# A change to a kernel

A Trainium2 kernel in raw Bass. Each change is traced through the code before it is run; then its result is given, and at the end why.

## The inputs

From the reference program:

~~~python
D_MODEL = 2048
BATCH = 1
SEQ = 256
DEPTH = 1
DEC_BATCH = 8
DEC_SEQ = 8
PAST_LEN = 256
PAGE_SIZE = 128
F32 = jnp.float32
N_META = 16
RMS_EPS = 1e-6
M_H = 4
M_DK = 128
M_DV = 256
M_CHUNK = 64
F_BIAS_INIT = 3.0
A_H = 8
A_DH = 128
IDX_H = 16
IDX_D = 64
TOPK_MAX = 256
Q_BLOCK = 128
REL_BUCKETS = 32
REL_MAX_DIST = 128
PEER_H = 8
PEER_DQ = 256
N_KEYS = 128
N_EXPERTS = N_KEYS * N_KEYS
PEER_TOPK = 16
PEER_BLOCK = 128
IN_SPLITS = (M_H * M_DK, M_H * M_DK, M_H * M_DV, M_H * M_DV, M_H, M_H,
             A_H * A_DH, A_H * A_DH, A_H * A_DH, IDX_H * IDX_D, IDX_D, IDX_H)
P_IN = sum(IN_SPLITS)
MIX = M_H * M_DV + A_H * A_DH
kernel_name = 'mlstm_dsa_peer_hybrid_step'
_drawn_inputs = setup_inputs
def setup_inputs(seed: int = 0) -> dict:
    key = jax.random.key(seed)
    ks = jax.random.split(key, 24)
    n_pages = PAST_LEN // PAGE_SIZE
    n_used = DEC_BATCH * n_pages
    n_pool = n_used + max(1, n_used // 4)
    def nrm(k, shape, s):
        return jax.random.normal(k, shape, F32) * s
    page_table = jax.random.permutation(ks[8], n_pool)[:n_used].reshape(DEC_BATCH, n_pages).astype(jnp.int32)
    return {
        'x_prompt': nrm(ks[0], (BATCH, SEQ, D_MODEL), 1.0),
        'x_sample': nrm(ks[1], (DEC_BATCH, DEC_SEQ, D_MODEL), 1.0),
        'cache_k': nrm(ks[2], (DEPTH, n_pool, PAGE_SIZE, A_H, A_DH), 1.0),
        'cache_v': nrm(ks[3], (DEPTH, n_pool, PAGE_SIZE, A_H, A_DH), 1.0),
        'cache_kidx': nrm(ks[4], (DEPTH, n_pool, PAGE_SIZE, IDX_D), 1.0),
        'state_C': nrm(ks[5], (DEPTH, DEC_BATCH, M_H, M_DK, M_DV), 0.1),
        'state_n': nrm(ks[6], (DEPTH, DEC_BATCH, M_H, M_DK), 0.1),
        'state_m': nrm(ks[7], (DEPTH, DEC_BATCH, M_H), 1.0),
        'page_table': page_table,
        'meta_tokens': nrm(ks[9], (N_META, D_MODEL), 1.0),
        'rel_bias': nrm(ks[10], (REL_BUCKETS, A_H), 0.5),
        'final_norm_g': 1.0 + nrm(ks[11], (D_MODEL,), 0.02),
        'norm1_g': 1.0 + nrm(ks[12], (DEPTH, D_MODEL), 0.02),
        'w_in': nrm(ks[13], (DEPTH, D_MODEL, P_IN), D_MODEL ** -0.5),
        'b_i': nrm(ks[14], (DEPTH, M_H), 0.1),
        'b_f': F_BIAS_INIT + nrm(ks[15], (DEPTH, M_H), 0.1),
        'mh_norm_g': 1.0 + nrm(ks[16], (DEPTH, M_H * M_DV), 0.02),
        'w_out': nrm(ks[17], (DEPTH, MIX, D_MODEL), MIX ** -0.5),
        'norm2_g': 1.0 + nrm(ks[18], (DEPTH, D_MODEL), 0.02),
        'peer_wq': nrm(ks[19], (DEPTH, D_MODEL, PEER_H * PEER_DQ), D_MODEL ** -0.5),
        'peer_k1': nrm(ks[20], (DEPTH, PEER_H, N_KEYS, PEER_DQ // 2), (PEER_DQ // 2) ** -0.5),
        'peer_k2': nrm(ks[21], (DEPTH, PEER_H, N_KEYS, PEER_DQ // 2), (PEER_DQ // 2) ** -0.5),
        'peer_u': nrm(ks[22], (DEPTH, N_EXPERTS, D_MODEL), D_MODEL ** -0.5),
        'peer_v': nrm(ks[23], (DEPTH, N_EXPERTS, D_MODEL), PEER_H ** -0.5),
    }
def setup_inputs(seed=0):
    import zlib
    import numpy as np
    out = dict(_drawn_inputs(seed))
    spreads = {}
    factors = {'final_norm_g': 8.423, 'b_f': 8.0, 'mh_norm_g': 3.107, 'norm2_g': 3.274}
    for name, (base, spread) in spreads.items():
        noise = np.random.default_rng([zlib.crc32(name.encode()), seed]).standard_normal(out[name].shape)
        drawn = base * np.exp(spread * noise) if base else spread * noise
        out[name] = __import__('jax').numpy.asarray(drawn.astype(out[name].dtype))
    for name, factor in factors.items():
        out[name] = (out[name] * factor).astype(out[name].dtype)
    return out
~~~

## The kernel

This version passes the check below. Parts that the changes do not touch are left out, as marked.

~~~python
from contextlib import ExitStack
import numpy as np
import concourse.bass as bass
from concourse import mybir
ALU = mybir.AluOpType
ACT = mybir.ActivationFunctionType
F32 = mybir.dt.float32
I32 = mybir.dt.int32
U32 = mybir.dt.uint32
FR = mybir.dt.float32r
AX_X = mybir.AxisListType.X
P = 128
D = 2048
KC = D // P
META, SEQ, SB, ST = 16, 256, 8, 8
TP = META + SEQ
TS = SB * ST
T = TP + TS
N = SEQ + TS
MH, DK, DV = 4, 128, 256
AH, DH = 8, 128
IH, ID = 16, 64
TOPK_P = 64
PAST, PAGE = 256, 128
TOPK_S = (PAST + ST) // 4
KS = PAST + ST
QW = AH * ST // 2
QG = AH // 2 * (QW + ST)
NK = 128
PH, PK = 8, 16
BUCKETS = 32
EPS = 1e-6
NEG = -1.0e30
GONE = -3.0e38
C_MQ, C_MK, C_MV, C_MO = 0, 512, 1024, 2048
C_IG, C_FG = 3072, 3076
C_AQ, C_AK, C_AV, C_IQ, C_IK, C_IW = 3080, 4104, 5128, 6152, 7176, 7240
J_MQ, J_MK, J_MV, J_MO, J_AQ, J_AK, J_AV, J_IQ = 0, 4, 8, 16, 24, 32, 40, 48
NJ = 56
TILES = NJ + 2
SLOTS = [*range(J_IQ, J_IQ + 8), *range(J_IQ)]
IX_FIRST = 18
NO_META = {*range(J_MQ, J_MQ + 4), *range(J_MO, J_MO + 8), *range(J_AQ, J_AQ + 8), *range(J_IQ, J_IQ + 8)}
NAT = [(0, 128), (128, 128), (256, 16), (TP, TS)]
XTILES = [(0, 128), (128, 128), (256, 80)]
NTILES = [(0, 128), (128, 128), (256, 64)]
BTW = 400
# ... lines 48 to 53 stand in the diff
HSTEPS = 6
POINTS_B = 2 * KC + 3 + 4 + 2 * KC + 1 + 8
LD = 256
SMALL_LOADS = 11
SM_W = (128, 80)
SM = 208
def bucket_of(rel):
    rel = np.maximum(rel, 0)
    half = BUCKETS // 2
    nf = np.maximum(rel, 1).astype(np.float32)
    scale = np.float32(np.log(128 / half))
    large = half + (np.log(nf / np.float32(half)).astype(np.float32) / scale * np.float32(BUCKETS - half)).astype(np.int32)
    return np.where(rel < half, rel, np.minimum(large, BUCKETS - 1))
def constants():
    p = np.arange(P)
    out = {}
    out["ident"] = np.eye(P)
    out["ones"] = np.ones((P, P))
    out["iota"] = np.tile(np.arange(P), (P, 1))
    s = np.arange(TP)
    out["causal_p"] = np.stack([np.where(s[None] <= META + 128 * i + p[:, None], 0, NEG) for i in range(2)], 1).reshape(P, -1)
    t = META + np.arange(SEQ)
    out["decay_p"] = np.stack([np.where(c + p[:, None] <= t[None], 0, NEG) for c, _ in NAT[:3]], 1).reshape(P, -1)
    r = np.arange(TS)
    same = r[:, None] // ST == r[None] // ST
    out["decay_s"] = np.where(same & (r[:, None] <= r[None]), 0, NEG)
    ks = np.arange(KS)
    out["causal_s"] = np.where(ks[None] <= PAST + (r % ST)[:, None], 0, NEG)
    out["head_row"] = (np.arange(MH)[:, None, None] == np.arange(MH)[None, :, None]).repeat(P, 2).reshape(MH, -1)
    out["spread_h"] = np.arange(IH)[:, None] == (p // ST)[None]
    out["same_t"] = (p % ST)[:, None] == np.tile(np.arange(ST), SB)[None]
    ht = np.arange(AH * ST)
    out["pick_b"] = ((r // ST)[:, None, None] == np.arange(SB)[None, :, None]) & ((r % ST)[:, None, None] == (ht % ST)[None, None])
    out["pick_b"] = out["pick_b"].reshape(TS, -1)
    out["flip"] = np.eye(P)[::-1]
    out["flip_t"] = np.kron(np.eye(AH), np.eye(ST)[::-1])
    out["bucket_hot"] = np.arange(BUCKETS)[:, None] == bucket_of(271 - np.arange(RW))[None]
    at, packed, col = {}, [], 0
    for name, a in out.items():
        at[name] = (col, a.shape)
        packed.append(np.pad(a.astype(np.float32), ((0, P - a.shape[0]), (0, 0))))
        col += a.shape[1]
    return at, np.concatenate(packed, 1)
def plan_jobs():
    jobs = []
    for i in range(3):
        jobs += [("x", i, q) for q in range(KC // 4)]
    early = [(key, n % 8) for n, key in enumerate(jobs)] + [(("gcols",), 4), (("bias", 0), 5), (("bias", 1), 6)] + [(("bt", h), 4 + h % 4) for h in range(AH)]
    early += [(("wcol",), 4)] + [(("ix", *divmod(k, IH)), 4 + (k + 1) % 4) for k in range(2 * IH)]
    jobs = [("natki",)]
    jobs += [("nat", i, q) for i in range(4) for q in range(7)]
    jobs += [("cols",), ("n0",), ("bs",)]
    for h in range(MH):
# ... lines 107 to 112 left out
    jobs += [("nout",)]
    for i in range(2):
        jobs += [("wrep",)] if i else []
        for h in range(AH + 3):
            jobs += [("aL", i, h)] if h < AH else []
            jobs += [("sI", h)] if h < SB and i else []
            jobs += [("aP", i, h - 2)] if 2 <= h < AH + 2 else []
            jobs += [("sScore",)] if h == AH and i else []
            jobs += [("aO", i, h - 3)] if h >= 3 else []
    jobs = early + [(key, n % 8) for n, key in enumerate(jobs)]
    lane = 0
    for q in range(SB + 2):
        for key, at_ in (("sL", q), ("sP", q - 1)):
            if 0 <= at_ < SB:
                jobs.append(((key, at_), lane % 6))
                lane += 1
    jobs.append((("sQ",), lane % 6))
    jobs += [(("sO",), 6), (("sT2",), 5)]
    query_jobs = lambda t: [(("qt", t, 0), 0), (("qt", t, 1), 1), (("pS", t, 0), 2), (("qt", t, 2), 3), (("pS", t, 1), 0),
                            (("qt", t, 3), 1), (("pS", t, 2), 2), (("pS", t, 3), 3)]
    pair_jobs = lambda key: [((key, t, 2 * f + d), 2 * (t - 1) + d) for f in range(2) for t in (1, 2) for d in range(2)]
    jobs += [(("wo", 0, d), d) for d in range(4)] + [(("xt", 0, q), 4 + q) for q in range(4)]
    jobs += [(("wq", 0, 0), 0), (("wq", 0, 1), 1), (("qt", 0, 0), 4), (("pS", 0, 0), 6), (("qt", 0, 1), 5), (("wq", 0, 2), 2), (("wq", 0, 3), 3),
             (("pS", 0, 1), 7), (("qt", 0, 2), 0), (("qt", 0, 3), 1), (("pS", 0, 2), 2), (("pS", 0, 3), 3)]
    jobs += pair_jobs("wo") + [(("xt", t, q), q) for t in (1, 2) for q in range(4)]
    jobs += pair_jobs("wq") + query_jobs(1) + query_jobs(2)
    order, home, turn, used = {}, {}, {}, [0] * 8
    for n, (key, b) in enumerate(jobs):
        order[key], home[key], turn[key] = n, b, used[b]
        used[b] += 1
    return order, home, turn
def build(nc, a, o, consts, const_at):
    JOB, HOME, TURN = plan_jobs()
    ctx = ExitStack()
    base = 16512
    def at(name, offset, shape, dt=F32):
        return nc.alloc_sbuf_tensor_at(name, shape, dt, offset=base + offset, align_bytes=4)
    def sem(name):
        return ctx.enter_context(nc.semaphore(name))
    UV_DR = a["peer_uv"]
    ROUNDS = [PH * PK, PH * PK, PH * PK // 2]
    FIRST = [0, PH * PK, 2 * PH * PK]
    TOTAL = sum(ROUNDS)
    COLS = [P, P, TS]
    def tile_of(r):
        t = 0 if r < FIRST[1] else 1 if r < FIRST[2] else 2
        return t, r - FIRST[t]
    def rounds_by(point):
        return min(point, POINTS_B) * 3 // 2 + max(0, point - POINTS_B)
    def full_read(eng, n):
        part, k = n // KC, n % KC
        if k == KC - 1:
# ... lines 165 to 189 stand in the diff
        sp.wait_ge(S["iqz_done"], 1)
        full_rows(a["w_out"][0], 0, range(3))
        xp, xs = a["x_prompt"][0], a["x_sample"].rearrange("b t d -> (b t) d")
        yp, ys = o["y_prompt"][0], o["y_sample"].rearrange("b t d -> (b t) d")
        take(sp, ("sP", SB - 1))
        full_rows(a["w_out"][0], 0, range(3, KC // 2))
        evacuated(sp, ("sT2",))
        sp.dma_start(h1[0][:], xp[0:P]).then_inc(S["xr_in"], 16)
        full_rows(a["w_out"][0], 0, range(KC // 2, KC))
        broadcast(g2, a["norm2_g"][0], "g2_in")
        full_rows(a["peer_wq"][0], 1, range(KC // 2))
        sp.dma_start(kT12[:], a["keys"].rearrange("d (n k) -> d n k", n=2 * PH)).then_inc(S["keys_in"], 16)
        full_rows(a["peer_wq"][0], 1, range(KC // 2, KC))
        take(sp, ("wq", 0, 3))
# ... lines 204 to 212 stand in the diff
        for d in range(4):
            part = slice(512 * d, 512 * d + 512)
            sp.wait_ge(S["y_done"], 3 + d)
            out(ys[:, part], h1[2][0:TS, part])
    def tail_tensor(pe, open_bank, close, flip):
        def add_rows(r):
            t, j = tile_of(r)
            w = COLS[t]
            if j == 0:
                if t == 0:
                    banks_idle(pe, ("pS", 0, 3), range(4, 8))
                elif t == 1:
                    banks_idle(pe, ("pS", 2, 3), range(4))
                elif t == 2:
                    pe.wait_ge(S["y_done"], 1)
                for d in range(4):
                    pe.matmul(accs[t][d][0:w, :], ident[:, 0:w], h1[t][:, 512 * d:512 * d + 512], start=True, stop=False, skip_group_check=True)
            pe.wait_ge(S["diag_done"], r + 1)
            pe.wait_ge(row_in[r % NG], 16 * (r // NG + 1))
            for d in range(4):
                mm = pe.matmul(accs[t][d][0:w, :], diag[r % ND][:, 0:w], rows_in[r % NG][:, D + 512 * d:D + 512 * d + 512],
                               start=False, stop=(j == ROUNDS[t] - 1), skip_group_check=True)
            mm.then_inc(S["acc_done"], 1)
        def sample_turn():
            b = open_bank(("sT2",))
            evacuated(pe, ("sO",))
            for c in range(AH // 2):
                mm = flip(b[:, c * P:(c + 1) * P], outS[:, c * DH:(c + 1) * DH], P)
            close(mm)
        def query(t, q, what):
            b = open_bank((what, t, q))
            evacuated(pe, (("wq" if what == "qt" else "qt"), t, q))
            for n in range(4):
                part = slice((4 * q + n) * P, (4 * q + n + 1) * P)
                if what == "qt":
                    mm = flip(b[:, n * P:(n + 1) * P], qqn[t][:, part], P)
                else:
                    mm = pe.matmul(b[:, n * P:(n + 1) * P], x2T[t][:, 4 * q + n, :], kT12[:, 4 * q + n, :], start=True, stop=True)
            close(mm)
        def first_query(k):
            if k == KC - 4:
                query(0, 0, "qt")
            elif k == KC - 3:
                pe.wait_ge(S["keys_in"], 16)
                query(0, 0, "pS")
            elif k == KC - 2:
                query(0, 1, "qt")
        def product(part, lhs, beside):
            key = ("wo", "wq")[part % 2]
            if part < 2:
                outs = [open_bank((key, 0, d)) for d in range(4)]
                if part == 0:
                    pe.wait_ge(S["lhs_lo"], 1)
                def cell(k, d):
                    n = KC * part + k
                    pe.wait_ge(S["wk_lo"], n + 1)
                    cols = slice(512 * d, 512 * d + 512)
                    pe.matmul(outs[d][:], lh[:, k, :], wfh[n % NH][:, cols], start=(k == 0), stop=False)
                    pe.matmul(outs[d][:], ll[:, k, :], wfh[n % NH][:, cols], start=False, stop=False)
                    mm = pe.matmul(outs[d][:], lh[:, k, :], wfl[n % NF][:, cols], start=False, stop=(k == KC - 1))
                    if k == KC - 1:
                        close(mm)
                    elif d == 3:
                        mm.then_inc(S["wk_used"], 1)
                for k in range(KC - 4):
                    if part and k % 4 == 0:
                        evacuated(pe, ("xt", 0, k // 4))
                    for d in range(4):
                        cell(k, d)
                    if k == 0 and part == 0:
                        sample_turn()
                if part:
                    evacuated(pe, ("xt", 0, 3))
                for d in range(2):
                    for k in range(KC - 4, KC - 1):
                        cell(k, d)
                for d in range(2):
                    cell(KC - 1, d)
                for k in range(KC - 4, KC):
                    for d in (2, 3):
                        cell(k, d)
                    if part and k < KC - 1:
                        beside(k)
                return
# ... lines 297 to 310 stand in the diff
            tiles = ((0,), (1, 2))[g]
            if g:
                pe.wait_ge(S["mix_dup"], 1)
            product(2 * g, (mixB, mix2), beside)
            for _ in range(3):
                beside()
            for t in tiles:
                for q in range(4):
                    b = open_bank(("xt", t, q))
                    pe.wait_ge(S["x2n_done"], 4 * t + q + 1)
                    for n in range(4):
                        mm = flip(b[:, n * P:(n + 1) * P], x2n[t][:, (4 * q + n) * P:(4 * q + n + 1) * P], P)
                    close(mm)
                    if q % 2:
                        beside()
            if g == 0:
                product(1, (), first_query)
                for q, what in ((1, "pS"), (2, "qt"), (3, "qt"), (2, "pS"), (3, "pS")):
                    query(0, q, what)
                return
            evacuated(pe, ("xt", tiles[-1], 3))
            product(2 * g + 1, [x2T[t] for t in tiles], beside)
            beside()
            for t in tiles:
                for q, what in ((0, "qt"), (1, "qt"), (0, "pS"), (2, "qt"), (1, "pS"), (3, "qt"), (2, "pS"), (3, "pS")):
                    query(t, q, what)
                    if what == "pS":
                        beside()
        project(0, lambda: None)
        point, done = [0], [0]
        def beside():
            point[0] += 1
            while done[0] < rounds_by(point[0]) - 1:
                add_rows(done[0])
                done[0] += 1
        project(1, beside)
        while done[0] < TOTAL:
            add_rows(done[0])
            done[0] += 1
    def weight_high(act, n):
# ... lines 351 to 360 stand in the diff
            nc.scalar.activation(gate[t][:, h, :], gate[t][:, h, :], ACT.Exp, accum_out=gsum[t][:, h:h + 1]).then_inc(S["gate_exp"], 1)
        def row_squares(t):
            w = COLS[t]
            act.wait_ge(S["acc_done"], FIRST[t] + ROUNDS[t])
            for d in range(4):
                ins = nc.scalar.activation(h1[t][0:w, 512 * d:512 * d + 512], accs[t][d][0:w, :], ACT.Square, accum_out=ssq[0:w, d:d + 1])
            ins.then_inc(S["sums_sq"], 1)
        def row_root(t):
            w = COLS[t]
            act.wait_ge(S["sums_ms"], t + 1)
            nc.scalar.activation(ssq[0:w, 0:1], ssq[0:w, 0:1], ACT.Sqrt).then_inc(S["sums_rms"], 1)
        def one_gelu(r):
            t, j = tile_of(r)
            act.wait_ge(S["dot_done"], r + 1)
            nc.scalar.activation(dots[t % 2][:, j:j + 1], dots[t % 2][:, j:j + 1], ACT.Gelu).then_inc(S["gelu_done"], 1)
            if t and j == 0:
                row_squares(t - 1)
            if t and j == 1:
                row_root(t - 1)
        def evacuate(key, dst):
            b = take(act, key)
            give(nc.scalar.copy(dst, b[:] if len(dst.shape) == 2 else b[:].rearrange("p (n w) -> p n w", n=4)), key)
        def project(g, beside):
            tiles = ((0,), (1, 2))[g]
            def squares_of(t, d):
                evacuated(act, ("wo", t, d))
                part = slice(512 * d, 512 * d + 512)
                return nc.scalar.activation(x2n[t][:, part], h1[t][:, part], ACT.Square, accum_out=nst[t][:, d:d + 1])
            if g == 0:
                for n in range(3, KC):
                    weight_high(act, n)
                nc.scalar.activation(nst[0][:, 6:7], ident[:, 0:1], ACT.Sqrt)
                for d in range(2):
                    squares_of(0, d)
                for n in range(KC, KC + 2):
                    weight_high(act, n)
                for d in range(2, 4):
                    ins = squares_of(0, d)
                ins.then_inc(S["norm_sq"], 1)
            else:
# ... lines 401 to 406 stand in the diff
                ins.then_inc(S["norm_sq"], 1)
            beside()
            act.wait_ge(S["norm_ms"], g + 1)
            for t in tiles:
                ins = nc.scalar.activation(nst[t][:, 4:5], nst[t][:, 4:5], ACT.Sqrt)
            ins.then_inc(S["norm_rms"], 1)
            beside()
            beside()
            for t in tiles:
                for q in range(4):
                    if g:
                        evacuate(("xt", t, q), x2T[t][:, 4 * q:4 * q + 4, :])
                    else:
                        b = take(act, ("xt", 0, q))
                        nc.scalar.copy(lh[:, 4 * q:4 * q + 4, :], b[:].rearrange("p (n w) -> p n w", n=4)).then_inc(S["lhs_hi"], 1)
                    if q % 2:
                        beside()
            if g == 0:
                for n in range(KC + 2, 2 * KC):
                    weight_high(act, n)
                for q, what in ((0, "wq"), (1, "wq"), (0, "qt"), (0, "pS"), (1, "qt"), (2, "wq"), (3, "wq"),
                                (1, "pS"), (2, "qt"), (3, "qt"), (2, "pS"), (3, "pS")):
                    if what == "wq":
                        evacuate((what, 0, q), qqn[0][:, 512 * q:512 * q + 512])
                    else:
                        evacuate((what, 0, q), (x2T if what == "qt" else sc)[0][:, 4 * q:4 * q + 4, :])
                return
            else:
                for f in range(2):
                    for _ in range(KC):
                        beside()
                    if f == 0:
                        act.wait_ge(S["e_done"], PH)
                    for t in tiles:
                        for d in range(2 * f, 2 * f + 2):
                            evacuate(("wq", t, d), qqn[t][:, 512 * d:512 * d + 512])
            beside()
            for t in tiles:
                for q, what in ((0, "qt"), (1, "qt"), (0, "pS"), (2, "qt"), (1, "pS"), (3, "qt"), (2, "pS"), (3, "pS")):
                    evacuate((what, t, q), (x2T if what == "qt" else sc)[t][:, 4 * q:4 * q + 4, :])
                    if what == "pS":
                        beside()
        project(0, lambda: None)
        exp_gate(0, 0)
        point, done = [0], [0]
        gate_at = {HSTEPS * h - 1: (0, h) for h in range(1, PH)}
        for t in (1, 2):
            gate_at.update({POINTS_B + HSTEPS * (PH * (t - 1) + h) + 5: (t, h) for h in range(PH)})
        def beside():
            point[0] += 1
            while done[0] < min(rounds_by(point[0]), TOTAL):
                one_gelu(done[0])
                done[0] += 1
# ... lines 460 to 467 left out
    def tail_pool(pool):
        take(pool, ("wq", 0, 3))
# ... lines 470 to 481 left out
    def tail_vector(dve, link):
# ... lines 483 to 495 left out
        def head_step(t, h, u):
# ... lines 497 to 501 left out
            elif u == 2:
# ... lines 503 to 505 left out
            elif u == 3:
                next_pair(sums, pair, cand[:])
                nc.vector.tensor_tensor(gate[t][:, h, :], sums[:], sums[:, 0:1].to_broadcast([P, PK]), ALU.subtract).then_inc(S["best_done"], 1)
# ... lines 509 to 511 left out
            elif u == 4:
# ... lines 513 to 535 left out
        def row_mean(t):
# ... lines 537 to 539 left out
            nc.vector.tensor_scalar(ssq[0:w, 0:1], yst[0:w, 0:1], 1.0 / D, EPS, ALU.mult, ALU.add).then_inc(S["sums_ms"], 1)
        def row_out(t):
# ... lines 542 to 544 left out
            dve.wait_ge(S["gf_in"], 16)
            for d in range(4):
                part = slice(512 * d, 512 * d + 512)
                ins = nc.vector.scalar_tensor_tensor(h1[t][0:w, part], accs[t][d][0:w, :], yst[0:w, 1:2], gf[0:w, part], ALU.mult, ALU.mult)
                if t == 2 or d == 3:
                    ins.then_inc(S["y_done"], 1)
        def one_dot(r):
            t, j = tile_of(r)
            dve.wait_ge(row_in[r % NG], 16 * (r // NG + 1))
            u = rows_in[r % NG][:, 0:D]
# ... lines 555 to 561 left out
        def project(g, beside):
            tiles = ((0,), (1, 2))[g]
            def add_input(t, d):
                part = slice(512 * d, 512 * d + 512)
                b = take(dve, ("wo", t, d))
                give(nc.vector.tensor_tensor(h1[t][:, part], h1[t][:, part], b[:], ALU.add), ("wo", t, d))
# ... lines 568 to 588 left out
            for t in tiles:
                link(nc.vector.tensor_reduce(nst[t][:, 5:6], nst[t][:, 0:4], AX_X, ALU.add))
                ins = nc.vector.tensor_scalar(nst[t][:, 4:5], nst[t][:, 5:6], 1.0 / D, EPS, ALU.mult, ALU.add)
# ... lines 592 to 595 left out
            for t in tiles:
                link(nc.vector.reciprocal(nst[t][:, 5:6], nst[t][:, 4:5]))
                for q in range(4):
                    part = slice(512 * q, 512 * q + 512)
                    nc.vector.scalar_tensor_tensor(x2n[t][:, part], h1[t][:, part], nst[t][:, 5:6], g2[:, part], ALU.mult, ALU.mult).then_inc(S["x2n_done"], 1)
            if g == 0:
                for q in range(4):
                    b = take(dve, ("xt", 0, q))
                    dve.wait_ge(S["lhs_hi"], q + 2)
                    give(nc.vector.tensor_tensor(ll[:, 4 * q:4 * q + 4, :], b[:].rearrange("p (n w) -> p n w", n=4),
                                                 lh[:, 4 * q:4 * q + 4, :].bitcast(F32), ALU.subtract), ("xt", 0, q))
# ... lines 607 to 624 left out
        def beside():
            point[0] += 1
            last = min(rounds_by(point[0]), TOTAL)
            step = True
            while done[0] < last or step:
                r, done[0] = done[0], min(done[0] + 1, last)
                if r < last:
                    one_dot(r)
                if done[0] == last:
# ... lines 634 to 636 left out
                if r < last:
# ... lines 638 to 650 left out
    with ctx:
# ... lines 652 to 657 left out
        PR = 29696
        CH = T * 4
        projT = at("projT", PR, [P, NJ, T])
        xnat = at("xnat", PR, [P, 3, D])
        WR = PR + NJ * CH
        wring = [at(f"wring{s}", WR + s * 16384, [P, KC, LD]) for s in range(2)]
        mixA, mixB = [at(f"mix{n}", WR + 33024 + 8192 * n, [P, KC, P]) for n in range(2)]
        mixC = at("mixC", WR + 33024 + 16384, [P, KC, TS])
        mix = (mixA, mixB, mixC)
        NR = WR + 33024 + KC * CH
        mv_nat = at("mv_nat", NR, [P, 4, MH, DV + 1])
        av_nat = at("av_nat", NR + 16448, [P, 4, AH * DH])
        mk_nat = at("mk_nat", WR + 16448, [P, 4, MH * DK])
        g1 = at("g1", 8192, [P, D])
        squares = at("squares", 16384, [P, D])
        grow = at("grow", 6016, [56, P])
        xnh = at("xnh", NR + 512, [P, KC, T], FR)
        xnl = at("xnl", WR + 33024, [P, KC, T], FR)
        wh = [at(f"wh{s}", NR + 22016 + 8192 * s, [P, KC, P], FR) for s in range(2)]
        wl = [at(f"wl{s}", WR + s * 16384, [P, KC, LD], FR) for s in range(2)]
# ... lines 678 to 682 left out
        C0 = [at(f"C0_{s}", WR + s * 8224, [P, SB, DV + 1]) for s in range(2)]
# ... lines 684 to 700 left out
        cc = WR + 31232
# ... lines 702 to 712 left out
        pages = at("pages", small + 40, [1, SB * 2], I32)
        nrow = at("nrow", small + 104, [SB * MH, P])
        relb = at("relb", small + 616, [BUCKETS, AH])
        npr = at("npr", small + 648, [P, MH])
        nsa = at("nsa", small + 664, [P, SB * MH])
        nout = at("nout", WR + 33024 + 20480, [SB * MH, P])
        ML = PR + J_MV * CH
        decay = at("decay", ML, [P, 3, SEQ])
        gated = at("gated", ML + 3072, [P, 3, SEQ])
        hnorm = [at(f"hnorm{s}", ML + 6144 + 1024 * s, [P, DV]) for s in range(2)]
        kw = at("kw", ML + 8192, [P, 3, DK])
        cout = at("cout", ML + 9728, [P, DV])
        AV = PR + J_AV * CH
        qz = at("qz", AV, [P, SB, TS // 2 + ST])
        kwz = at("kwz", AV + 2304, [TS, SB, DK])
        relu = [at(f"relu{s}", AV + 6400 + s * 1088, [P, TP]) for s in range(3)]
        hnormS = at("hnormS", AV + 6400, [TS, DV])
        decayS = at("decayS", WR + 54016, [TS, TS])
        gatedS = at("gatedS", WR + 54272, [TS, TS])
        TS0 = NR + 32832
        sqS = at("sqS", TS0 + 3296, [TS, DV])
        stM = at("stM", TS0 + 4320, [TS, 3])
        MX = WR + 33024
        natk = [at(f"natk{s}", MX + s * 2048, [P, 512]) for s in range(2)]
        nki = at("nki", MX + 8320, [P, 4, ID])
        bt = at("bt", 8192, [P, AH, BTW])
        logit = [at(f"logit{s}", PR + 1088 * s, [P, TP]) for s in range(3)]
        probT = [at(f"probT{s}", PR + 3264 + s * 1536, [P, 3, P]) for s in range(2)]
        SI = PR + 16384
        iqz = at("iqz", WR + 24640, [P, SB, P])
        kiT = at("kiT", SI + 4096, [P, SB, KS])
        reluS = at("reluS", WR, [P, SB, KS])
        wz = at("wz", TS0, [P, SB * (TS + ST)])
        kT = [at(f"kT{s}", o_, [P, AH, KS]) for s, o_ in enumerate((NR, 113408))]
        pz = at("pz", 92672, [P, 2, AH, 2 * TS - ST])
        vpage = [at(f"vpage{s}", o_, [P, 2, AH * DH]) for s, o_ in enumerate((PR, PR + 8192, SI))]
        pzn = at("pzn", NR + 38400, [TS, AH, TS])
        newS = at("newS", NR + 40448, [AH * ST, TS])
        same8 = at("same8", NR + 40704, [TS, SB])
        qpad = at("qpad", 100352, [P, NQ, 2 * QG])
        scoreS = at("scoreS", 134752, [TS, KS])
        keepS = at("keepS", TS0 + 4352, [TS, KS])
        biasS = at("biasS", 133696, [AH * ST, KS])
        top8S = at("top8S", TS0 + 5408, [TS, 8])
        logitS = [at(f"logitS{s}", AV + 2304 + s * 1056, [AH * ST, KS]) for s in range(2)]
        stS = at("stS", AV + 4416, [AH * ST, 4])
        outS = at("outS", 8192, [P, AH * DH // 2])
        h1 = [at(f"h1_{n}", 8192 + 8192 * n, [P, D]) for n in range(3)]
        rows_in = [at(f"rows_in{n}", 32768 + 16384 * n, [P, 2 * D]) for n in range(NG)]
        diag = [at(f"diag{n}", 98304 + 512 * n, [P, P]) for n in range(ND)]
        wk = [at(f"wk{n}", 100352 + 4096 * n, [P, HD]) for n in range(NW)]
        full_at = [100352 + 8192 * n for n in range(3)] + [62464 + 8192 * n for n in range(3)]
# ... lines 765 to 770 stand in the diff
        sums = at("sums", TK, [P, PK])
        pair = at("pair", TK + 64, [P, PK], U32)
        best = at("best", TK + 128, [P, 2, PK])
        besti = at("besti", TK + 256, [P, 2, PK], U32)
        bestf = at("bestf", TK + 384, [P, 2, PK])
        place = at("place", TK + 512, [P, 2, PK], U32)
        placef = at("placef", TK + 640, [P, 2, PK])
        slot = at("slot", TK + 768, [P, 2, PK])
        cand = at("cand", TK + 896, [P, PK * PK])
        equal = at("equal", TK + 1920, [P, PK, PK])
        gsum = [at(f"gsum{n}", TK + 2944 + 32 * n, [P, PH]) for n in range(3)]
        ssq = at("ssq", TK + 3040, [P, 4])
        yst = at("yst", TK + 3056, [P, 4])
        nst = [at(f"nst{n}", TK + 3072 + 32 * n, [P, 8]) for n in range(3)]
        ident2 = at("ident2", TK + 3168, [P, TS])
        gf = at("gf", WR + 33024, [P, D])
        mix2 = at("mix2", 128512, [P, KC, P])
        x2n = [at(f"x2n{n}", 154368 + 8192 * n, [P, D]) for n in range(3)]
        x2T = [at(f"x2T{n}", o_, [P, KC, P]) for n, o_ in enumerate((178944, WR + 33024 + 8192, 128512))]
        qqn = [at(f"qqn{n}", o_, [P, D]) for n, o_ in enumerate((187136, 178944, 187136))]
        sc = [at(f"sc{n}", o_, [P, 2 * PH, NK]) for n, o_ in enumerate((187136, 178944, 187136))]
        kT12 = at("kT12", 195328, [P, 2 * PH, NK])
        g2 = at("g2", 203520, [P, D])
        expert = [at(f"expert{n}", 2048 + 512 * n, [P, PH * PK], I32) for n in range(3)]
        gate = [at(f"gate{n}", 3584 + 512 * n, [P, PH, PK]) for n in range(3)]
        dots = [at(f"dots{n}", 5120 + 512 * n, [P, PH * PK]) for n in range(2)]
        expert2 = at("expert2", small, [P, PH * PK // 2], I32)
        gate2 = at("gate2", small + 256, [P, PH * PK // 2])
        bank = [ctx.enter_context(nc.psum_tensor(f"bank{i}", [P, 512], F32)) for i in range(8)]
        accs = [bank[4:8], bank[0:4], bank[4:8]]
        rb_dram = nc.dram_tensor("rb_dram", (AH, RW), F32).ap()
        bank_free = [sem(f"bank_free{i}") for i in range(8)]
        mm_ready = sem("mm_ready")
        S = {n: sem(n) for n in (
            "const_in", "ki_sent", "v_sent", "m_sent", "nsa_done", "small_in", "x_in0", "x_in1", "x_in2", "g1_in", "mean_done", "rms_done",
            "gate_rows", "bhot_in", "bt_in", "act_step", "vec_step", "square", "square_used",
            "rnorm_sqrt", "rnorm_done", "xn_done", "xnh_done", "xnl_done", "w_hi", "w_lo", "w_in0", "w_in1",
            "proj_mm", "proj_lo", "proj_hi", "gates", "gates_ln", "rows_done", "rows_exp", "ones_set",
            "decay_done", "kw_done", "hn", "ssq", "rms", "cout_sent", "c_in0", "c_in1", "c_sent0", "c_sent1",
            "qz_zero", "kwz_done", "natk_sent0", "natk_sent1", "out_sent", "row_sent", "relu_used", "logit_done",
            "exp_done", "prob_done", "iqz_zero", "iqz_done", "ki_in", "iqz_half", "sO_done", "pz_zero", "knew_done", "wz_done", "keepS_done",
            "qpad_zero", "qpad_done", "k_in0", "k_in1", "v_in0", "v_in1", "v_in2", "logitS_done", "expS_done", "probS_done",
            "best_done", "gate_exp", "e_done", "wk_used", "wk_hi", "wk_lo", "lhs_hi", "lhs_lo", "xr_in", "g2_in", "keys_in", "norm_sq", "norm_ms", "norm_rms",
            "x2n_done", "mix_dup", "c_rows",
            "dot_done", "gelu_done", "diag_done", "acc_done", "sums_sq", "sums_ms", "sums_rms", "y_done", "gf_in",
        )}
        row_in = [sem(f"row_in{n}") for n in range(NG)]
        wk_in = [sem(f"wk_in{n}") for n in range(NW)]
        wf_in = [sem(f"wf_in{n}") for n in range(NF)]
        def take(eng, key):
            eng.wait_ge(mm_ready, JOB[key] + 1)
            return bank[HOME[key]]
        def give(ins, key):
# ... lines 824 to 826 left out
        def banks_idle(eng, key, which=range(8)):
# ... lines 828 to 843 left out
        def _(sp):
# ... lines 845 to 862 left out
            sp.dma_start(g1[:], bass.AP(tensor=g.tensor, offset=g.offset, ap=[[0, P], [1, D]])).then_inc(S["g1_in"], 16)
# ... lines 864 to 868 left out
            for r, g in ((0, a["norm1_g"][0]), (16, a["norm2_g"][0]), (32, a["final_norm_g"])):
# ... lines 870 to 907 left out
            for i, (_, w_) in enumerate(NAT):
                sp.dma_start(rows_out("kidx", i), nki[0:w_, i, :]).then_inc(S["ki_sent"], 16)
            for i, (_, w_) in enumerate(NAT):
# ... lines 911 to 973 left out
        def _(pe):
# ... lines 975 to 1004 left out
            for i, (_, w) in enumerate(XTILES):
# ... lines 1006 to 1040 left out
            for i, (c, w) in enumerate(NAT):
                mm = flip(b[0:w, ID * i:ID * i + ID], ikT[0:ID, c:c + w], ID)
            close(mm)
            for i, (c, w) in enumerate(NAT):
                for q, j in enumerate((J_MV, J_MV + 4, J_AV, J_AV + 4, J_AK, J_AK + 4, J_MK)):
# ... lines 1046 to 1052 left out
            for j, (c, w) in enumerate(NAT):
                mm = flip(b[0:w, MH * j:MH * j + MH], crow[:, c:c + w], MH)
            for j, (c, w) in enumerate(NTILES):
# ... lines 1056 to 1199 left out
        def _(act):
# ... lines 1201 to 1211 left out
            def token_high(i):
                c, w = XTILES[i]
                for q in range(4):
                    b = take(act, ("x", i, q))
                    nc.scalar.copy(xnh[:, 4 * q:4 * q + 4, c:c + w], b[:, 0:4 * w].rearrange("p (n w) -> p n w", n=4)).then_inc(S["xnh_done"], 1)
            def high(n):
# ... lines 1218 to 1222 left out
                nc.scalar.copy(wh[n % 2][:, :, 0:w], wring[b % 2][:, :, P * (n % 2):P * (n % 2) + w]).then_inc(S["w_hi"], 1)
            def tile_out(n):
                act.wait_ge(S["proj_mm"], n + 1)
                t0 = tile_tokens(n)
                if n == 0:
                    ins = nc.scalar.copy(ikT[:], bank[0][:, 0:T])
                elif n == 1:
                    ins = nc.scalar.mul(iwT[:], bank[1][64:64 + IH, 0:T], scale_i)
                else:
                    ins = nc.scalar.copy(projT[:, SLOTS[n - 2], t0:T], bank[n % 4][:, t0:T])
# ... lines 1233 to 1247 left out
            for n in range(TILES + 2):
# ... lines 1249 to 1259 left out
                elif n == 9:
# ... lines 1261 to 1263 left out
                elif n == 38:
                    name, count = evacuated_by(2 + SLOTS.index(J_MO + 7))
# ... lines 1266 to 1268 left out
            for i, (_, w) in enumerate(NAT):
                ins = nc.scalar.copy(nki[0:w, i, :], b[0:w, ID * i:ID * i + ID])
            give(ins, ("natki",))
            for i, (_, w) in enumerate(NAT):
                for q in (2, 3, 4, 5):
# ... lines 1274 to 1277 left out
                    give(nc.scalar.copy(dst, b[0:w, :]), ("nat", i, q))
            for h in range(MH):
                evacuated(act, ("mR", h))
                for j in range(3):
                    part = decay[0:NAT[j][1], j, SINCE[j]:SEQ]
                    ins = nc.scalar.activation(part, part, ACT.Exp)
# ... lines 1284 to 1298 left out
            for i in range(2):
                for h in range(AH + 3):
# ... lines 1301 to 1311 left out
                    if 2 <= h < AH + 2:
                        k = i * AH + h - 2
                        b = take(act, ("aP", i, h - 2))
                        nc.scalar.copy(probT[k % 2][:, 0:1 + i, :], b[:, 0:(1 + i) * P].rearrange("p (n w) -> p n w", n=1 + i))
                        give(nc.scalar.copy(probT[k % 2][0:META, 1 + i, :], b[0:META, (1 + i) * P:(2 + i) * P]), ("aP", i, h - 2))
                    if h >= 3:
                        b = take(act, ("aO", i, h - 3))
                        give(nc.scalar.copy(mix[i][:, AH + h - 3, :], b[:, 0:P]), ("aO", i, h - 3))
            act.wait_ge(S["pz_zero"], 1)
            act.wait_ge(S["m_sent"], 32)
            nc.scalar.copy(lh[:], mixA[:]).then_inc(S["lhs_hi"], 1)
            for q in range(SB + 1):
# ... lines 1324 to 1327 left out
                if q:
# ... lines 1329 to 1332 left out
                    give(nc.scalar.copy(pz[:, 0:2, :, TS - ST:TS], b[:, 0:2 * AH * ST].rearrange("p (n h t) -> p n h t", n=2, h=AH)), ("sP", n))
# ... lines 1334 to 1336 left out
            give(nc.scalar.copy(outS[:], b[:]), ("sO",))
            weight_high(act, 2)
            b = take(act, ("sT2",))
            give(nc.scalar.copy(mixC[:, AH:2 * AH, :], b[:].rearrange("p (h t) -> p h t", h=AH)), ("sT2",))
# ... lines 1341 to 1386 left out
        def _(dve):
# ... lines 1388 to 1392 left out
            def row_scale(i):
# ... lines 1394 to 1396 left out
                nc.vector.tensor_scalar(r, r, 1.0 / D, EPS, ALU.mult, ALU.add).then_inc(S["mean_done"], 1)
# ... lines 1398 to 1401 left out
            def token_low(i):
                c, w = XTILES[i]
                for q in range(4):
                    b = take(dve, ("x", i, q))
                    dve.wait_ge(S["xnh_done"], 4 * i + q + 1)
                    give(nc.vector.tensor_tensor(xnl[:, 4 * q:4 * q + 4, c:c + w], b[:, 0:4 * w].rearrange("p (n w) -> p n w", n=4),
                                                 xnh[:, 4 * q:4 * q + 4, c:c + w].bitcast(F32), ALU.subtract), ("x", i, q))
            def low(n):
                w = tile_width(n)
                dve.wait_ge(S["w_hi"], n + 1)
                part = slice(P * (n % 2), P * (n % 2) + w)
                ring = n // 2 % 2
                nc.vector.tensor_tensor(wl[ring][:, :, part], wring[ring][:, :, part], wh[n % 2][:, :, 0:w].bitcast(F32), ALU.subtract).then_inc(S["w_lo"], 1)
# ... lines 1415 to 1431 left out
            def gate_rows():
                link(nc.vector.tensor_tensor(rrow[:], bcum[:], mrow[:], ALU.subtract))
                nc.vector.tensor_tensor(crow[:], li[:], bcum[:], ALU.subtract)
# ... lines 1435 to 1462 left out
            for n in range(TILES + 2):
# ... lines 1464 to 1473 left out
                elif n == 3:
                    gate_inputs()
                elif n == 5:
                    dve.wait_ge(S["gates_ln"], 1)
                    link(nc.vector.scalar_tensor_tensor(lf[:], mrow[:], 0.0, tmp[:], ALU.min, ALU.subtract))
                    link(nc.vector.memset(tmp[:], 0.0))
                    scans([(0, TP, 0.0)])
                elif n == 6:
                    scans([(TP + ST * q, ST, m0[:, q:q + 1]) for q in range(SB)])
                elif n == 7:
                    gate_rows()
                elif 10 <= n < 10 + AH:
                    b = take(dve, ("bt", n - 10))
                    give(nc.vector.tensor_copy(bt[:, n - 10, :], b[:, 0:BTW]), ("bt", n - 10))
                elif 48 <= n < 56:
# ... lines 1489 to 1492 left out
                elif n == IX_FIRST:
# ... lines 1494 to 1503 left out
            for i, (_, w) in enumerate(NAT):
# ... lines 1505 to 1510 left out
            for j, (_, w) in enumerate(NAT):
                nc.vector.tensor_copy(ccol[0:w, j, :], b[0:w, MH * j:MH * j + MH])
            for j, (_, w) in enumerate(NTILES):
# ... lines 1514 to 1637 left out
            for q in range(SB + 1):
                if q == 2:
                    dve.wait_ge(S["lhs_hi"], 1)
                    nc.vector.tensor_tensor(ll[:], mixA[:], lh[:].bitcast(F32), ALU.subtract).then_inc(S["lhs_lo"], 1)
# ... lines 1642 to 1663 left out
INS = ["x_prompt", "x_sample", "cache_k", "cache_v", "cache_kidx", "state_C", "state_n", "state_m", "page_table",
       "meta_tokens", "rel_bias", "final_norm_g", "norm1_g", "w_in", "b_i", "b_f", "mh_norm_g", "w_out", "norm2_g",
       "peer_wq", "peer_k1", "peer_k2", "peer_u", "peer_v"]
OUTS = [("y_prompt", (1, SEQ, D)), ("y_sample", (SB, ST, D)),
# ... lines 1668 to 1671 left out
def kernel(**inputs):
# ... lines 1673 to 1676 left out
    for name in INS:
        arrays[f"in_{name}"] = np.ascontiguousarray(inputs[name])
        if name in ("cache_k", "cache_kidx", "peer_k1", "peer_k2", "peer_u", "peer_v"):
            continue
# ... lines 1681 to 1685 left out
    small = np.zeros((D, SM), w.dtype)
# ... lines 1687 to 1708 left out
~~~

## The check

Each version is built for the chip and then run in the instruction-level simulator with its race detector on. The run must end, and the outputs must be finite and agree with the reference within bounds. A version can fail by a data race, a semaphore race, a deadlock, NaN or inf, wrong values, a read of memory that it has not written, or a refusal by the build. The simulator fills memory that was never written with NaN and refuses most reads of bytes that still belong to an earlier tile.

## Change 1, to the kernel above

~~~diff
--- before.py
+++ after.py
@@ -48,6 +48,8 @@
 RW = 528
 NG, ND, NW, NF, NH = 4, 4, 6, 6, 4
 NQ = 3
+HELD = (KC - 2, KC - 1)
+RING = KC - len(HELD)
 SEEN = (META + P, TP)
 SINCE = (0, 112, 240)
 HD = 1024
@@ -165,25 +167,31 @@
             take(eng, (("wo", "wq")[part], 0, 3))
         else:
             eng.wait_ge(S["wk_used"], (KC - 1) * part + k + 1)
+    def raw_row(n):
+        return held[HELD.index(n)] if n in HELD else wf[n % NF]
+    def ring_row(part, f, k):
+        return RING * f + k if part == 2 else 2 * RING + KC * f + k
     def tail_sync(sp, out):
         def full_rows(w, part, rows_=range(KC)):
             for k in rows_:
                 n = KC * part + k
                 if n >= NF:
                     full_read(sp, n - NF)
-                sp.dma_start(wf[n % NF][:], w[P * k:P * k + P, :]).then_inc(wf_in[n % NF], 16)
+                sp.dma_start(raw_row(n)[:], w[P * k:P * k + P, :]).then_inc(wf_in[n % NF], 16)
         def weight_rows(w, part):
-            for row in range(2 * KC):
-                r = 2 * KC * (part - 2) + row
-                k, f = row % KC, row // KC
+            for f, k in ((f, k) for f in range(2) for k in range(KC)):
+                if part == 2 and k in HELD:
+                    continue
+                r = ring_row(part, f, k)
+                last = r - NW - 2 * RING
                 if r < NW:
                     full_read(sp, 2 * KC - 1)
+                elif last < 0:
+                    sp.wait_ge(S["wk_used"], 2 * (KC - 1) + r - NW + 1)
+                elif last % KC == KC - 1:
+                    take(sp, ("wq", 2, 2 * (last // KC) + 1))
                 else:
-                    last = r - NW
-                    if last % KC == KC - 1:
-                        take(sp, (("wo", "wq")[last // (2 * KC)], 2, 2 * (last // KC % 2) + 1))
-                    else:
-                        sp.wait_ge(S["wk_used"], 2 * (KC - 1) + last - last // KC + 1)
+                    sp.wait_ge(S["wk_used"], 2 * (KC - 1) + 2 * RING + last - last // KC + 1)
                 sp.dma_start(wk[r % NW][:], w[P * k:P * k + P, HD * f:HD * f + HD]).then_inc(wk_in[r % NW], 16)
         def broadcast(dst, src, done):
             sp.dma_start(dst[:], bass.AP(tensor=src.tensor, offset=src.offset, ap=[[0, P], [1, D]])).then_inc(S[done], 16)
@@ -204,9 +212,9 @@
         sp.dma_start(h1[1][:], xp[P:2 * P]).then_inc(S["xr_in"], 16)
         for n in range(2):
             sp.dma_start(h1[2][TS * n:TS * n + TS, :], xs).then_inc(S["xr_in"], 16)
-        broadcast(gf, a["final_norm_g"], "gf_in")
         weight_rows(a["w_out"][0], 2)
         weight_rows(a["peer_wq"][0], 3)
+        broadcast(gf, a["final_norm_g"], "gf_in")
         for t in range(2):
             sp.wait_ge(S["y_done"], t + 1)
             out(yp[P * t:P * t + P], h1[t][:])
@@ -297,14 +305,19 @@
             for f in range(2):
                 outs = [[open_bank((key, t, 2 * f + d)) for d in range(2)] for t in (1, 2)]
                 for k in range(KC):
-                    r = 2 * KC * (part - 2) + KC * f + k
-                    pe.wait_ge(wk_in[r % NW], 16 * (r // NW + 1))
+                    kept = part == 2 and k in HELD
+                    if kept:
+                        weights = [held[HELD.index(k)][:, HD * f + 512 * d:HD * f + 512 * d + 512] for d in range(2)]
+                    else:
+                        r = ring_row(part, f, k)
+                        pe.wait_ge(wk_in[r % NW], 16 * (r // NW + 1))
+                        weights = [wk[r % NW][:, 512 * d:512 * d + 512] for d in range(2)]
                     for n in range(2):
                         for d in range(2):
-                            mm = pe.matmul(outs[n][d][:], lhs[n][:, k, :], wk[r % NW][:, 512 * d:512 * d + 512], start=(k == 0), stop=(k == KC - 1))
+                            mm = pe.matmul(outs[n][d][:], lhs[n][:, k, :], weights[d], start=(k == 0), stop=(k == KC - 1))
                             if k == KC - 1:
                                 close(mm)
-                    if k < KC - 1:
+                    if k < KC - 1 and not kept:
                         mm.then_inc(S["wk_used"], 1)
                     beside()
         def project(g, beside):
@@ -351,10 +364,10 @@
         act.wait_ge(wf_in[n % NF], 16 * (n // NF + 1))
         if n >= NH:
             full_read(act, n - NH)
-        nc.scalar.copy(wfh[n % NH][:], wf[n % NF][:]).then_inc(S["wk_hi"], 1)
+        nc.scalar.copy(wfh[n % NH][:], raw_row(n)[:]).then_inc(S["wk_hi"], 1)
     def weight_low(dve, n):
         dve.wait_ge(S["wk_hi"], n + 1)
-        nc.vector.tensor_tensor(wfl[n % NF][:], wf[n % NF][:], wfh[n % NH][:].bitcast(F32), ALU.subtract).then_inc(S["wk_lo"], 1)
+        nc.vector.tensor_tensor(wfl[n % NF][:], raw_row(n)[:], wfh[n % NH][:].bitcast(F32), ALU.subtract).then_inc(S["wk_lo"], 1)
     def tail_scalar(act, link):
         def exp_gate(t, h):
             act.wait_ge(S["best_done"], PH * t + h + 1)
@@ -401,6 +414,7 @@
                 for f in range(2):
                     for _ in range(KC):
                         beside()
+                    take(act, ("wo", 2, 2 * f + 1))
                     for t in tiles:
                         for d in range(2):
                             ins = squares_of(t, 2 * f + d)
@@ -765,6 +779,7 @@
         wf = [at(f"wf{n}", o_, [P, D]) for n, o_ in enumerate(full_at)]
         wfl = [at(f"wfl{n}", o_, [P, D], FR) for n, o_ in enumerate(full_at)]
         wfh = [at(f"wfh{n}", o_, [P, D], FR) for n, o_ in enumerate((46080, 54272, 29696, 37888))]
+        held = [at(f"held{n}", o_, [P, D]) for n, o_ in enumerate((WR + 33024, 162560))]
         lh = at("lh", 16640, [P, KC, P], FR)
         ll = at("ll", 176384, [P, KC, P], FR)
         TK = 124928
~~~

### Trace

1. The diff, hunk by hunk.
 - Constants: `HELD = (14, 15)`, `RING = 14`.
 - `raw_row`, `ring_row`, `full_rows`, `weight_rows`: the targets of rows n = 14, 15, the numbering of the six `wk` slots, thresholds on `wk_used`, slots of `wk_in`.
 - `broadcast(gf, ...)` moves after both `weight_rows` calls.
 - `product`: in part 2, k = 14, 15 read `held` and give no `wk_used` increment.
 - `weight_high`, `weight_low`: the source becomes `raw_row(n)`.
 - `project(1)` on ACT: a `take(act, ("wo", 2, 2 * f + 1))` before the squares.
 - Two new tiles `held`, [P, 2048] F32, at `WR + 33024` and 162560.

2. Addresses. T = 336, CH = 1344, WR = 29696 + 75264 = 104960. `held[0]` covers 137984 to 146176, which is `mixA` and also `gf`. `held[1]` covers 162560 to 170752, which is exactly `x2n[1]`, and lies over `xnh`, `mv_nat` (159488 to 175936) and `kT[0]` (159488 to 167936). `mixB` and `x2T[1]` start at 146176, `x2n[0]` ends at 162560, `x2n[2]` starts at 170752 and `ll` at 176384; none of them touches `held`. `mix2` ends at 136704.

3. Does the load of row 14 overwrite `mixA` while it is needed? `full_rows` runs `full_read(sp, 8)`, so SP waits for `wk_used` >= 9. The first product on PE began behind `pe.wait_ge(S["lhs_lo"], 1)`, which DVE raises on the instruction that reads `mixA` into `ll`; that instruction came after `lhs_hi`, raised by the ACT copy of `mixA`. Product 0 uses `lh` and `ll`. Both printed readers of `mixA` are ordered before the DMA. Closed.

4. Does row 15 overwrite a live `mv_nat` or `kT[0]`? SP has passed `evacuated(sp, ("sT2",))` and then needs `wk_used` >= 10. Those increments sit on product matmuls, issued after the attention matmuls and sample jobs, and the Trainium skill's TensorE page states that matmuls start and complete in program order. PE's reads of `mv_nat` and `kT[0]` are therefore over. Some tile definitions (lines 684 to 712) and the users of `kT` are left out; nothing printed lives at that address later, except `x2n[1]`.

5. Row conversion for n = 14. The DMA goes to `held[0]` with `wf_in[2]`, its third increment; ACT waits 16 * (14 // 6 + 1) = 48. ACT copies `held[0]` to `wfh[2]` after `full_read(act, 10)`. DVE writes `wfl[2]` at 116736, no longer in place. Can that write meet PE still reading row 8 in `wfl[2]`? The chain is `wk_used` >= 9, SP's DMA, `wf_in[2]`, ACT, `wk_hi` >= 15, DVE. Row 8's raw data was read by ACT and DVE in earlier instructions, and its PE reads depend on them. For n = 15 the slot is 3 and the same chain has `wk_used` >= 10. Row 20 reloads `wf[2]` only after `wk_used` >= 15, which is row 14's d = 3 matmul, issued after d = 0..2 of the same row. `raw_row(30)` and `raw_row(31)` are ordinary, since `HELD` names absolute rows of part 0.

6. Do the held bytes exist for part 2? PE waited `wk_lo` >= 15 and 16 in part 0, and `wk_lo` follows the landing of the DMA through `wf_in`, `wk_hi`. The part 2 reads come later on PE. Both conversions only read `held`. The slice for f = 1, d = 1 is 1536:2048 of a whole `w_out` row, matching `w[P*k:P*k+P, HD*f:...]`. Operands are F32 SBUF against F32 `mixB`/`mix2`, as with `wk`.

7. Ring numbers. Part 2: f = 0 gives r = 0..13, f = 1 gives 14..27. Part 3: 28..43 and 44..59. SP skips exactly the rows where PE has `kept`, so `wk_in[r % 6]` agrees on both sides: r = 14 uses slot 2 with value 48.
 - r = 0..5 wait `full_read(sp, 31)`, a take of ("wq", 0, 3).
 - r = 6: `wk_used` >= 31, the first part 2 increment after 30.
 - r = 20: >= 45; row 14 is the fifteenth ring row, 30 + 15 = 45.
 - r = 33: >= 58, row 27, the last part 2 increment.
 - r = 34: last = 0, >= 59, row 28.
 - r = 49: last = 15, row 43, which has no increment; the take is ("wq", 2, 1), the close of f = 0.
 - r = 50: last = 16, 30 + 28 + 16 - 1 + 1 = 74; part 3 gives 15 for f = 0 and one more, 58 + 16 = 74.
 - r = 59: last = 25, >= 83, row 53 being the tenth row of f = 1: 58 + 15 + 10 = 83.
 All match. Each freed slot's row was itself waited for by PE before its increment, so `wk_in` rounds stay separate. If an omitted line waited on a part 2 or 3 `wk_used` count it could shift, but none is printed.

8. `close` at k = 15 in part 2 is outside the kept condition, so ("wo", t, 2f + d) still raises `mm_ready` for four banks per f. `start` at k = 0 and `stop` at k = 15 remain; the kept rows accumulate between them.

9. `held[1]` against `x2n[1]`. ACT's `squares_of(1, d)` writes `x2n[1]` as its output. At f = 0 it writes columns 0:1024, while f = 1 still needs columns 1024:2048 of `held[1]`; the halves are disjoint. Is the f = 0 half still being read? `evacuated(act, ("wo", 1, 0))` alone would not cover the t = 2 matmuls at k = 15. The new take of ("wo", 2, 1) waits for the close of n = 1, d = 1, the last matmul of that f; `pair_jobs` lists wo 1 0, 1 1, 2 0, 2 1, the order of the closes. At f = 1 the take is ("wo", 2, 3), after every read of columns 1024:2048. DVE's write of `x2n[1]` follows the norm chain, later still. Closed.

10. Can the new take deadlock? It holds no bank. ACT has finished its 16 `beside` calls; PE reaches the close at k = 15 after 15 of its own, whose rounds lag by one (`rounds_by(point[0]) - 1`). The gelus PE needs are already issued. ACT was about to wait for evacuation of the same batch of closes, so no cycle arises.

11. `gf` over `held[0]`. The broadcast is issued after SP's wait `wk_used` >= 83, far past the 58 that ends part 2's ring, and the kept reads at k = 14, 15 precede part 3 in PE order. Does DVE stall on `gf_in` too early? `row_out(0)` needs accumulation round 128. POINTS_B = 80 and `rounds_by(80)` = 120, so inside `project(1)` DVE does not reach round 128; all weight rows are used before that. `gf_in` can be met. SP's `y_done` waits come after the broadcast.

12. Weighing. No printed line leaves a conflict, a miscounted threshold or a cycle. The riskiest new access is ACT's write of `x2n[1]` over `held[1]`, closed by `take(act, ("wo", 2, 2 * f + 1))` together with the disjoint column halves. What remains is a left-out tile or `wk_used` wait. The forecast is that the version passes.

Verdict before the run: it passes the check (chance of passing: 88 in 100).

### Result

The version passed the check. It also gave the right result on a Trainium2 chip.

## Why change 1 passed

A near version failed with a data race:

~~~text
RaceCondition: Single-core race (core 0)
WRITE(x2n1_213) without proper synchronization with prior op READ(held1_188) which is PE instruction #4093, but this WRITE is only synchronized with PE instructions through #4091.
Prior Instruction I-5830 :  PE Matmult out=[dt.float32@bank2_set:[[512, 128], [1, 512]]] in=[dt.float32@held1_188_set:[[2048, 128], [1, 512]], dt.float32@mix2_211_set+1920:[[2048, 128], [1, 128]]] start_tensor_calc=False stop_tensor_calc=True tile_size=(128, 128) tile_position=(0, 0)  update:S[mm_ready]++1
[cut]
~~~

From that version to this one:

~~~diff
--- before.py
+++ after.py
@@ -415,4 +415,5 @@
                     for _ in range(KC):
                         beside()
+                    take(act, ("wo", 2, 2 * f + 1))
                     for t in tiles:
                         for d in range(2):
~~~

The most fragile place is `held[1]`, placed at 162560, the address of `x2n[1]`. For k = 14 and 15 PE reads `held` as weights, while `squares_of(1, d)` on ACT writes `x2n[1]` at the end of each `f`. Before each such write only `evacuated(act, ("wo", t, d))` stood there, and it covers PE's matmuls only through the close of that `t` and `d`. The t = 2 matmuls are issued after the t = 1 ones and read the same 512 columns.

The near version shows this. Its message pairs a write of `x2n1_213` with a PE read of `held1_188` into bank2, with `mix2_211_set+1920` as the stationary operand. 1920 = 15 * 128, so this is k = 15, t = 2, d = 0, f = 0. The write was ordered only through #4091, likely the bank0 matmul of ("wo", 1, 0), while the read is #4093.

The added `take(act, ("wo", 2, 2 * f + 1))` waits for the last close of that `f`. Matmuls complete in program order (the Trainium skill's TensorE page), so every earlier read of `held[1]` is over. At f = 0 the squares write columns 0:1024, and f = 1 still reads 1024:2048; the second take covers those. The rule, from message and code: a write over aliased bytes must wait for their last reader, not just for the evacuation of a bank that was closed before that reader.

The trace in hindsight. The forecast was right. Step 9 decided it: it noted that `evacuated(act, ("wo", 1, 0))` "alone would not cover the t = 2 matmuls at k = 15", which is the pair in the near version's message, and closed it with the added take and the disjoint column halves. Recounted: the addresses of step 2, the thresholds 31, 45, 58, 59, 74 and 83 of step 7, and 120 rounds at 80 points in step 11. Steps 4 and 7 left doubts on omitted tile definitions, `kT` users and `wk_used` waits; the pass settles these for the simulator, and the chip run gave the right result.

To carry over. When a buffer kept for later matmuls shares bytes with another engine's output tile, check that the first overwrite waits for the last matmul that reads those bytes, across all token tiles, and not only for the bank whose result it consumes.
